# A change to a kernel

A Trainium2 kernel in raw Bass. Each change is traced through the code before it is run; then its result is given, and at the end why.

## The inputs

From the reference program:

~~~python
D_MODEL = 1024
BATCH = 1
SEQ = 512
DEPTH = 2
N_MIXERS = 2
N_NSA_LAYERS = (DEPTH + 1) // 2
N_RG_LAYERS = DEPTH // 2
EPS = 1e-6
NSA_HEADS = 16
NSA_GROUPS = 4
NSA_HPG = NSA_HEADS // NSA_GROUPS
HEAD_DIM = 64
CMP_STRIDE = 16
CMP_BLOCK = 2 * CMP_STRIDE
CMP_HIDDEN = 256
SEL_BLOCK = 64
SEL_TOP_N = 8
WINDOW = 512
Q_BLOCK = 128
N_BRANCH = 3
Q_DIM = NSA_HEADS * HEAD_DIM
KV_DIM = NSA_GROUPS * HEAD_DIM
NSA_IN = Q_DIM + 6 * KV_DIM + N_BRANCH * NSA_HEADS
RNN_WIDTH = 1408
RNN_BLOCKS = 16
RNN_BLOCK_W = RNN_WIDTH // RNN_BLOCKS
CONV_WIDTH = 4
RG_C = 8.0
FFN_HIDDEN = ((8 * D_MODEL // 3 + 255) // 256) * 256
N_ATTN_LAYERS = (DEPTH + 1) // 2
N_RWKV_LAYERS = DEPTH // 2
DA_HEADS = 8
DA_HEAD_DIM = D_MODEL // (2 * DA_HEADS)
DA_QBLOCK = 128
RMS_EPS = 1e-5
RW_HEAD = 64
RW_HEADS = D_MODEL // RW_HEAD
RW_DECAY_LORA = max(32, int(round(1.8 * D_MODEL ** 0.5 / 32)) * 32)
RW_AAA_LORA = max(32, int(round(1.8 * D_MODEL ** 0.5 / 32)) * 32)
RW_GN_EPS = 64e-5
def setup_inputs(seed=0):
    out = dict(first_inputs(seed))
    for name, value in second_inputs(seed + 1).items():
        if name != "x":
            out[name + "_2"] = value
    return out
def setup_inputs(seed=0):
    import zlib
    import numpy as np
    out = dict(_drawn_inputs(seed))
    spreads = {}
    factors = {'nsa_cmp_pos': 3.14,
     'nsa_q_gain': 5.862,
     'nsa_k_gain': 5.378,
     'rg_b_a': 8.0,
     'rg_b_x': 8.0,
     'attn_subln_g_2': 6.655,
     'rw_w1_2': 8.0,
     'rw_w2_2': 8.0,
     'rw_a0_2': 5.053,
     'rw_k_k_2': 7.627,
     'rw_k_a_2': 5.778,
     'rw_lnx_g_2': 21.73,
     'rw_lnx_b_2': 25.229,
     'moe_rg_b_2': 4.776,
     'moe_re_b_2': 6.945}
    for name, (base, spread) in spreads.items():
        noise = np.random.default_rng([zlib.crc32(name.encode()), seed]).standard_normal(out[name].shape)
        drawn = base * np.exp(spread * noise) if base else spread * noise
        out[name] = __import__('jax').numpy.asarray(drawn.astype(out[name].dtype))
    for name, factor in factors.items():
        out[name] = (out[name] * factor).astype(out[name].dtype)
    return out
~~~

## The kernel

This version passes the check below. Parts that the changes do not touch are left out, as marked.

~~~python
import math
from contextlib import ExitStack
import concourse.bass as bass
from concourse import mybir
F32 = mybir.dt.float32
F32R = mybir.dt.float32r
BF16 = mybir.dt.bfloat16
I32 = mybir.dt.int32
U32 = mybir.dt.uint32
P = 128
SEQ = 512
D = 1024
KD = D // P
# ... lines 14 to 16 left out
RNN = 1408
RB = 16
RW = RNN // RB
KR = RNN // P
# ... lines 21 to 28 left out
        self.eng, self.sem, self.n, self.base = eng, sem, 0, None
    def link(self, ins):
        self.n += 1
        ins.then_inc(self.sem, 1)
        self.eng.wait_ge(self.sem, self.n if self.base is None else self.base + self.n)
        return ins
# ... lines 35 to 62 left out
class EarlyWeights:
    def __init__(self, B, name, st, kt, cols, loads, tile=None, head=0, second=False, side="left"):
        self.B, self.head = B, head
# ... lines 66 to 73 left out
        if head:
            self.hi = st.enter_context(B.nc.sbuf_tensor(name + "_h0", [P, head, cols], F32R, side=side))
            self.lo = st.enter_context(B.nc.sbuf_tensor(name + "_l0", [P, head, cols], F32R, side=side))
# ... lines 77 to 83 left out
    def load(self, sp):
        for dst, src in self.loads:
            sp.dma_start(dst, src).then_inc(self.loaded, 16)
        if self.second is not None:
            for dst, src in self.second_loads:
                sp.dma_start(dst, src).then_inc(self.second_loaded, 16)
def dense(B, name, n, tiles, kt, kp, width, loads, x, act_body=None, dve_body=None, unrolled=False, xhi=None, xlo=None, is_split=False, pool_body=None, dve_head=None, norm=None, early=None, sp_tail=None, slots=None, coming=None):
    nc, ACT, ALU = B.nc, B.ACT, B.ALU
    with ExitStack() as st:
# ... lines 93 to 95 left out
        whi = st.enter_context(nc.sbuf_tensor(name + "_whi", [kp, 2, kt, tiles * width], F32R))
        wlo = st.enter_context(nc.sbuf_tensor(name + "_wlo", [kp, 2, kt, tiles * width], F32R))
# ... lines 98 to 101 left out
        ps = st.enter_context(nc.psum_tensor(name + "_ps", [P, 2 * tiles, SEQ], F32))
# ... lines 103 to 117 left out
        def _(sp):
            def load(i, slot, r):
                if early and is_first(i) or ahead and is_second(i):
                    return
                if not first(i):
                    sp.wait_ge(lo_done, i - 1)
                for dst, src in loads(slots[slot], i):
                    sp.dma_start(dst, src).then_inc(w_loaded[slot], 16)
# ... lines 126 to 135 left out
        def _(pe):
            def products(i, slot, r):
# ... lines 138 to 147 left out
                for o, k in order:
# ... lines 149 to 153 left out
                    high, low = whi[:, slot, k, cols], wlo[:, slot, k, cols]
                    if is_first(i) and k < head:
                        high, low = early.hi[:, k, cols], early.lo[:, k, cols]
# ... lines 157 to 210 left out
        def _(dve):
# ... lines 212 to 246 left out
            def split():
                if norm:
                    norm.ready_to_scale(dve)
                    for k in range(kt + 1):
                        if k < kt:
                            norm.scale(dve, k)
                        if k:
                            dve.wait_ge(x_hi_done, k)
                            norm.remainder(k - 1, xlo[:, k - 1], xhi[:, k - 1]).then_inc(x_split, 1)
# ... lines 256 to 262 left out
        last = B.nc.tensor.matmul(out[c * 32:(c + 1) * 32, 0:P], B.ones_d[:, 0:32], src[:, c * P:(c + 1) * P], start=(k == 0), stop=(k == KD - 1))
# ... lines 264 to 266 left out
        last = B.nc.tensor.matmul(out[:, c * P:(c + 1) * P], B.ident[:, 32 * c:32 * c + 1].broadcast_to([P, P]), rows, start=True, stop=True)
    return last
class RmsModulate:
    def __init__(self, B, name, st, gain, layer, part, scaled, rstd, summed_early=False):
        nc = B.nc
        self.summed_early = summed_early
        self.B, self.gain, self.layer, self.part, self.t, self.rstd = B, gain, layer, part, scaled, rstd
        self.coef = st.enter_context(nc.sbuf_tensor(name + "_coef", [P, KD], F32))
        self.ps = st.enter_context(nc.psum_tensor(name + "_ps", [P, SEQ], F32))
# ... lines 276 to 280 left out
    def square(self, act):
        B = self.B
        for k in self.on_act:
            B.nc.scalar.activation(self.t[:, k], B.xT[:, k], B.ACT.Square).then_inc(self.act_squared, 1)
    def square_rest(self, dve):
        B = self.B
# ... lines 287 to 289 left out
        B = self.B
# ... lines 291 to 301 left out
        B = self.B
# ... lines 303 to 305 left out
        B = self.B
# ... lines 307 to 309 left out
        B, ALU = self.B, self.B.ALU
        B.nc.vector.scalar_tensor_tensor(out=self.coef[:], in0=B.modT[:, self.layer, self.part + 1], scalar=1.0,
                                         in1=B.cols(self.gain, self.layer * KD, KD), op0=ALU.add, op1=ALU.mult).then_inc(self.coef_ready, 1)
# ... lines 313 to 319 left out
        B, ALU = self.B, self.B.ALU
        B.nc.vector.scalar_tensor_tensor(out=self.t[:, k], in0=B.xT[:, k], scalar=self.coef[:, k:k + 1], in1=self.ps[:],
                                         op0=ALU.mult, op1=ALU.mult).then_inc(self.scaled, 1)
    def remainder(self, k, xlo, xhi):
        B, ALU = self.B, self.B.ALU
        return B.nc.vector.scalar_tensor_tensor(out=xlo, in0=self.t[:, k], scalar=B.modT[:, self.layer, self.part, k:k + 1],
                                                in1=xhi.bitcast(F32), op0=ALU.add, op1=ALU.subtract)
def constants(B, norm, early):
    nc, A = B.nc, B.A
    ACT, ALU = B.ACT, B.ALU
    with ExitStack() as st:
        ps = st.enter_context(nc.psum_tensor("c_ps", [P, 7, 512], F32))
# ... lines 332 to 340 left out
        B.cmp_mask = st.enter_context(nc.sbuf_tensor("c_cmp_mask", [P, TC, 32], F32))
        B.router_loaded = nc.alloc_semaphore("router_loaded")
        B.ahead_loaded = [nc.alloc_semaphore(f"ahead_loaded{u}") for u in range(AHEAD)]
        B.y_dram = nc.dram_tensor("expert_rows", (ROOM * BLK, D), F32, kind="Internal").ap()
        pool_chain, turned, taken, masks_zero = B.sem("c_pool_chain"), B.sem("c_turned"), B.sem("c_taken"), B.sem("c_masks_zero")
        block = st.enter_context(nc.Block())
        B.vec = {}
# ... lines 348 to 368 left out
        def _(dve):
# ... lines 370 to 378 left out
            for u in range(4):
                dve.wait_ge(turned, u + 1)
                for q in range(2):
                    nc.vector.tensor_copy(B.xT[:, 2 * u + q], ps[:, (2 * u + q) % 4]).then_inc(taken, 1)
# ... lines 383 to 394 left out
        def _(act):
# ... lines 396 to 401 left out
            act.wait_ge(taken, KD)
# ... lines 403 to 434 left out
        def _(pe):
            pe.wait_ge(x_loaded, 16)
            pe.wait_ge(pool_chain, 2)
            for u in range(4):
                if u >= 2:
                    pe.wait_ge(taken, 2 * (u - 1))
# ... lines 441 to 464 left out
            pe.wait_ge(taken, KD)
# ... lines 466 to 469 left out
def add_mixed(B, layer, part, tiles=2):
# ... lines 471 to 477 left out
def ffn(B, layer, next_weights=None):
# ... lines 479 to 482 left out
    with ExitStack() as st:
# ... lines 484 to 492 left out
        early = EarlyWeights(B, f"ffn{layer}_out", st, KF, P, out_loads, out_first, head=KD)
        with ExitStack() as s2:
# ... lines 495 to 497 left out
            gated = s2.enter_context(nc.sbuf_tensor(f"ffn{layer}_silu", [P, 2, SEQ], F32))
# ... lines 499 to 503 left out
            def product(dve, i, slot, ps):
                nc.vector.tensor_tensor(h[:, slot], gated[:, slot], ps[:, 1], ALU.mult).then_inc(h_chain, 1)
                dve.wait_ge(h_chain, i * 2 + 1)
                row = lambda T: T[:, bass.ds(i, 1)].rearrange("p o t -> p (o t)")
                nc.vector.tensor_copy(row(hhi), h[:, slot]).then_inc(h_chain, 1)
# ... lines 509 to 518 left out
def nsa(B):
# ... lines 520 to 531 left out
    with ExitStack() as st:
# ... lines 533 to 540 left out
        early = EarlyWeights(B, "nsa_in", x_scope, KD, 2 * P, loads, head=7)
# ... lines 542 to 561 left out
        with ExitStack() as s2:
            whi_g = s2.enter_context(nc.sbuf_tensor("cp_whi_g", [P, KD, 48], F32R))
            wlo_g = s2.enter_context(nc.sbuf_tensor("cp_wlo_g", [P, KD, 48], F32R))
            gT = s2.enter_context(nc.sbuf_tensor("cp_gT", [48, SEQ], F32))
# ... lines 566 to 568 left out
            w1 = s2.enter_context(nc.sbuf_tensor("cp_w1", [P, 2, 16, 256], F32))
# ... lines 570 to 584 left out
            psH = s2.enter_context(nc.psum_tensor("cp_psH", [P, 2, 2, P], F32))
# ... lines 586 to 594 left out
            turned, v_taken, squared, summed, rooted, root_inverted, q_scaled, inverted = (B.sem("cp_" + s) for s in (
# ... lines 596 to 606 left out
            def _(pe):
# ... lines 608 to 642 left out
                for u in range(12):
                    pe.wait_ge(squared, u + 1)
# ... lines 645 to 683 left out
            def _(act):
                def square(u):
                    nc.scalar.activation(sq[:, u % 4], projT[:, HEADED[u]], ACT.Square).then_inc(squared, 1)
# ... lines 687 to 700 left out
                nc.scalar.activation(gT[:], psT[0:48], ACT.Sigmoid).then_inc(gate_done, 1)
# ... lines 702 to 710 left out
                nc.scalar.activation(ksq[:], psO[:, 0:4 * NC], ACT.Square).then_inc(keys_squared, 1)
# ... lines 712 to 719 left out
            def _(dve):
# ... lines 721 to 764 left out
                for h in range(2):
                    half = slice(h * HD, (h + 1) * HD)
# ... lines 767 to 780 left out
        early = EarlyWeights(B, "nsa_out", st, KD, 256, out_loads, head=KD // 2, second=True)
        nsa_attention(B, projT, kz, kcz, vnat, vcz, gates, ohi, olo, early)
        dense(B, "nsa_out", 4, 2, KD, P, P, out_loads, None, dve_body=add_mixed(B, 0, 2), xhi=ohi, xlo=olo, is_split=True, early=early, slots=(out_first[:], early.second[:]))
def nsa_attention(B, projT, kz, kcz, vnat, vcz, gates, ohi, olo, early):
# ... lines 785 to 792 left out
    with ExitStack() as st:
# ... lines 794 to 797 left out
        sums = sb("sums", [P, KEEP, 2])
# ... lines 799 to 809 left out
        taken = [B.sem(f"na_taken{h}") for h in range(2)]
        valued, hi_taken, out_taken = (B.sem("na_" + s) for s in ("valued", "hi_taken", "out_taken"))
        c_scored, c_shifted, c_exped, c_weighed, c_normed, c_turned, c_taken, c_valued, chain_sem = (
            B.sem("na_c_" + s) for s in ("scored", "shifted", "exped", "weighed", "normed", "turned", "taken", "valued", "chain"))
# ... lines 814 to 818 left out
        def _(sp):
            early.load(sp)
            for r, (layer, part) in enumerate(PARTS):
# ... lines 822 to 825 left out
        def _(pe):
            def scores(v):
# ... lines 828 to 831 left out
                for h in range(2):
                    half = slice(h * HD, (h + 1) * HD)
# ... lines 834 to 847 left out
            def turn(u):
                it, i, b = UNITS[u]
                pe.wait_ge(normed, u + 1)
                for h in range(2):
                    if u:
                        pe.wait_ge(taken[h], u)
# ... lines 854 to 856 left out
            def value(u):
                it, i, b = UNITS[u]
                for h in range(2):
                    pe.wait_ge(taken[h], u + 1)
# ... lines 861 to 877 left out
            def modulation_rows(r):
                pe.wait_ge(m_loaded, 16 * (r + 1))
                if r:
                    pe.wait_ge(m_added, r)
                for k in range(KD):
                    for t in range(4):
                        last = nc.tensor.matmul(psC[t * 32:(t + 1) * 32, 0:256], B.cond[:, k:k + 1].broadcast_to([P, 32]), modw[:, k, t * 256:(t + 1) * 256],
                                                start=(k == 0), stop=(k == KD - 1))
                last.then_inc(m_summed, 1)
# ... lines 887 to 894 left out
            for u in range(U):
# ... lines 896 to 906 left out
                if l == 3:
                    value_blocks(it)
                    if rounds_of[it] > 0:
                        modulation_rows(first_round[it])
# ... lines 911 to 916 left out
        def _(dve):
# ... lines 918 to 941 left out
            def take_turned(u):
# ... lines 943 to 946 left out
                V.tensor_copy(probT[:, u % 2, 1, 0:(i + 1) * P], psT[:, 1, 0:(i + 1) * P]).then_inc(taken[1], 1)
# ... lines 948 to 982 left out
        def _(act):
# ... lines 984 to 1000 left out
            def take_turned(u):
# ... lines 1002 to 1005 left out
                nc.scalar.activation(probT[:, u % 2, 0, 0:(i + 1) * P], psT[:, 0, 0:(i + 1) * P], ACT.Copy).then_inc(taken[0], 1)
# ... lines 1007 to 1036 left out
def rg_lru(B):
# ... lines 1038 to 1040 left out
    PAD = 3
    GROUP = 3
    with ExitStack() as st:
        yhi = st.enter_context(nc.sbuf_tensor("rg_yhi", [P, KR, SEQ], F32R))
        ylo = st.enter_context(nc.sbuf_tensor("rg_ylo", [P, KR, SEQ], F32R))
        came = st.enter_context(nc.sbuf_tensor("rg_came", [P, KD * 2 * P], F32))
        out_loads = lambda w, i: [(w[:, :, :], w_out[:, :, bass.ds(i * P, P)])]
        early = EarlyWeights(B, "rg_out", st, KR, P, out_loads, came[:, 0:KR * P].rearrange("p (k n) -> p k n", k=KR))
        scope = ExitStack()
        gT = scope.enter_context(nc.sbuf_tensor("rg_gT", [P, KR, SEQ], F32))
        conv = scope.enter_context(nc.sbuf_tensor("rg_conv", [P, KR, SEQ], F32))
        inner = scope.enter_context(nc.sbuf_tensor("rg_inner", [P, 2, SEQ], F32))
        decay = scope.enter_context(nc.sbuf_tensor("rg_decay", [P, 2, KR], F32))
        xhi = yhi[:, 0:KD]
        xlo = ylo[:, 0:KD]
        band = scope.enter_context(nc.sbuf_tensor("rg_band", [P, 2, (3 * KR - 2) * P], F32))
        x_scope = ExitStack()
        in_second = x_scope.enter_context(nc.sbuf_tensor("rg_in_w1", [P, KD, 2 * P], F32))
        raw = x_scope.enter_context(nc.sbuf_tensor("rg_raw", [P, 2, PAD + SEQ], F32))
        band_at = lambda t, j: (3 * t - 1 + (j - t + 1)) * P
        pieces = []
        for n in range(RB):
            at = n * RW
            while at < (n + 1) * RW:
                t = at // P
                end = min((t + 1) * P, (n + 1) * RW)
                pieces.append((n, t, at, end))
                at = end
        tanhed, gelued, convolved, conv_chain, cubed, band_zeroed, band_loaded = (
            B.sem("rg_" + s) for s in ("tanhed", "gelued", "convolved", "conv_chain", "cubed", "band_zeroed", "band_loaded"))
        def gelu_tanh(act, i):
            act.wait_ge(cubed, i + 1)
            nc.scalar.activation(inner[:, i % 2], inner[:, i % 2], ACT.Tanh, scale=math.sqrt(2.0 / math.pi)).then_inc(tanhed, 1)
        def gelu_product(dve, i):
            dve.wait_ge(tanhed, i + 1)
# ... lines 1076 to 1081 stand in the diff
            if i >= 2:
                act.wait_ge(gelued, i - 1)
            nc.scalar.activation(inner[:, slot], ps[:, 0], ACT.Square)
            if i >= 2:
                act.wait_ge(convolved, i - 1)
            else:
                act.wait_ge(conv_chain, 1)
            return nc.scalar.activation(raw[:, slot, PAD:], ps[:, 1], ACT.Copy)
        def convolve(dve, i, slot, ps):
# ... lines 1091 to 1104 stand in the diff
            pool.wait_ge(band_zeroed, 1)
            for g, name in enumerate(("rg_w_a", "rg_w_x")):
                for n, t, at, end in pieces:
                    c = band_at(t, t) + n * RW - t * P
                    pool.dma_start(band[at - t * P:end - t * P, g, c:c + RW], A[name][0, n, at - n * RW:end - n * RW, :]).then_inc(band_loaded, 16)
            pool.wait_ge(band_loaded, 16 * 2 * len(pieces))
        def pad(dve):
            nc.vector.memset(raw[:, :, 0:PAD], 0.0).then_inc(conv_chain, 1)
        dense(B, "rg_in", KR, 2, KD, P, P,
              lambda w, i: [(w[:, :, 0:P], w_in[:, :, i * P:(i + 1) * P]),
                            (w[:, :, P:2 * P], w_in[:, :, i * P + RNN:(i + 1) * P + RNN])],
              None, act_body=take, dve_body=convolve, xhi=xhi, xlo=xlo, unrolled=True, norm=RmsModulate(B, "n1_1", x_scope, "norm1_g", 1, 0, gT[:, 0:KD], conv[:, KR - 1]), pool_body=load_band, dve_head=pad, slots=(came[:].rearrange("p (k n) -> p k n", k=KD), in_second[:]))
        x_scope.close()
        with ExitStack() as s2:
            sb = lambda name, shape: s2.enter_context(nc.sbuf_tensor("rga_" + name, shape, F32))
            a = sb("a", [P, 2 * GROUP, SEQ])
            th = sb("th", [P, 2 * GROUP, SEQ])
            ig = sb("ig", [P, GROUP, SEQ])
            q = sb("q", [P, 2, SEQ])
            t = sb("t", [P, 6, KR])
            modw = sb("modw", [P, 2, 2 * D])
            ps = s2.enter_context(nc.psum_tensor("rga_ps", [P, 6, SEQ], F32))
# ... lines 1127 to 1129 left out
            modrow = inner
            ada_w = A["ada_w"][1].rearrange("(k p) n -> p k n", p=P)
            chain_sem, multiplied, gated, tanhed_a, lam_ready, lam_exp, decay_ready = (
                B.sem("rga_" + s) for s in ("chain", "multiplied", "gated", "tanhed", "lam_ready", "lam_exp", "decay_ready"))
            products, decayed, squared, widened, rooted, scanned, y_ready, y_split = (B.sem("rga_" + s) for s in (
                "products", "decayed", "squared", "widened", "rooted", "scanned", "y_ready", "y_split"))
# ... lines 1136 to 1147 stand in the diff
                def modulation_rows(m):
                    k, h = m // 2, m % 2
                    pe.wait_ge(m_loaded[h], 16 * (k + 1))
                    for t in range(4):
                        last = nc.tensor.matmul(ps_m[t * 32:(t + 1) * 32, h], B.cond[:, k:k + 1].broadcast_to([P, 32]), modw[:, h, t * 512:(t + 1) * 512],
                                                start=(k == 0), stop=(k == KD - 1))
                    last.then_inc(m_summed, 1)
                def turn_modulation():
                    pe.wait_ge(m_rowed, 1)
                    pe.wait_ge(gated, 2 * KR)
                    for h in range(2):
                        for j in range(4):
                            last = nc.tensor.transpose(ps[:, h, j * P:(j + 1) * P], modrow[:, h, j * P:(j + 1) * P], B.ident[:])
                    last.then_inc(m_turned, 1)
# ... lines 1162 to 1178 stand in the diff
                gelu_tanh(act, KR - 1)
# ... lines 1180 to 1188 stand in the diff
                def split(group):
                    for j in group:
                        act.wait_ge(y_ready, j + 1)
                        nc.scalar.activation(yhi[:, j], conv[:, j], ACT.Copy).then_inc(y_split, 1)
                for m, group in enumerate(groups):
# ... lines 1194 to 1223 stand in the diff
                            pool.wait_ge(widened, j - 1)
                        nc.gpsimd.tensor_tensor(q[:, j % 2], a[:, j % SL], a[:, j % SL], ALU.mult).then_inc(squared, 1)
            @block.vector
            def _(dve):
                chain = Chain(dve, chain_sem)
# ... lines 1229 to 1234 stand in the diff
                chain.link(nc.vector.reciprocal(t[:, 3], t[:, 3]))
                chain.link(nc.vector.tensor_tensor(t[:, 3], t[:, 3], t[:, 2], ALU.mult))
                chain.link(nc.vector.tensor_tensor(t[:, 4], t[:, 3], t[:, 3], ALU.mult))
                chain.link(nc.vector.tensor_scalar(t[:, 5], t[:, 4], 1.0 / 19.0, None, ALU.mult))
# ... lines 1239 to 1241 left out
                chain.link(nc.vector.tensor_scalar(t[:, 0], t[:, 0], 0.0, 8.0, ALU.max, ALU.mult))
                chain.link(nc.vector.scalar_tensor_tensor(out=decay[:, 0], in0=t[:, 5], scalar=16.0, in1=t[:, 0], op0=ALU.mult, op1=ALU.add))
                nc.vector.tensor_scalar(decay[:, 1], decay[:, 0], -1.0, None, ALU.mult).then_inc(decay_ready, 1)
                def split(group):
# ... lines 1246 to 1257 stand in the diff
                        chain.link(nc.vector.tensor_tensor(conv[:, j], conv[:, j], th[:, j % SL], ALU.mult))
# ... lines 1259 to 1265 stand in the diff
                    nc.vector.tensor_tensor(B.modT[:, 1, 2 + 2 * h:4 + 2 * h].rearrange("p a (h j) -> p (a h) j", j=4),
                                            ps[:, h].rearrange("p (j t x) -> p t j x", t=4, x=32)[:, :, :, 0],
                                            B.cols("ada_b", (8 + 2 * h) * KD, 2 * KD).rearrange("p (t j) -> p t j", j=4), ALU.add)
        scope.close()
        dense(B, "rg_out", KD, 1, KR, P, P,
              out_loads, None, dve_body=add_mixed(B, 1, 2, tiles=1), xhi=yhi, xlo=ylo, is_split=True, early=early)
ALPHA = (2 * 2) ** 0.25
def add_deepnorm(B):
    nc, ALU = B.nc, B.ALU
    def body(dve, i, slot, ps):
# ... lines 1276 to 1302 left out
def diff_attention(B, early_in, right):
# ... lines 1304 to 1307 left out
    N = KD * TC
    LAST = TC - 1
    with ExitStack() as st:
# ... lines 1311 to 1313 left out
        early = EarlyWeights(B, "da_out", st, KD, 256, out_loads, head=KD // 2)
        with ExitStack() as s2:
# ... lines 1316 to 1318 left out
            dense(B, "da_in", 12, 2, KD, P, P, qkv_loads(B), B.xT, early=early_in, slots=(early_in.w[:], odd[:]),
                  act_body=lambda i, slot, ps: nc.scalar.activation(projT[:, bass.ds(i * 2, 2)], ps, ACT.Copy, scale=SC if i < 4 else 1.0),
# ... lines 1321 to 1330 left out
            scored, maxed, exped, combined, turned, taken, valued, o_taken, squared, v_turned, v_taken = (B.sem("da_" + x) for x in (
                "scored", "maxed", "exped", "combined", "turned", "taken", "valued", "o_taken", "squared", "v_turned", "v_taken"))
# ... lines 1333 to 1342 left out
            def _(sp):
                early.load(sp)
# ... lines 1345 to 1349 left out
            def _(pe):
                def scores(v):
# ... lines 1352 to 1354 left out
                    for c in range(2):
                        h = slice(c * HD, (c + 1) * HD)
# ... lines 1357 to 1370 left out
                def turn(u):
                    pe.wait_ge(combined, u + 1)
                    if u >= 2:
                        pe.wait_ge(taken, u - 1)
# ... lines 1375 to 1377 left out
                def value(u):
                    n, i = u // TC, u % TC
                    pe.wait_ge(taken, u + 1)
# ... lines 1381 to 1415 left out
            def _(act):
# ... lines 1417 to 1428 left out
                def square(n):
# ... lines 1430 to 1432 left out
                    nc.scalar.activation(sq[:], onat[:, n], ACT.Square).then_inc(squared, 1)
                def root(half):
                    act.wait_ge(varied, half + 1)
                    part = slice(16 * half, 16 * half + 16)
# ... lines 1437 to 1444 left out
                for u in range(N):
# ... lines 1446 to 1451 left out
                    nc.scalar.activation(diffT[:, u % 2, 0:keys(u)], psT[:, u % 2, 0:keys(u)], ACT.Copy).then_inc(taken, 1)
# ... lines 1453 to 1466 left out
            def _(dve):
# ... lines 1468 to 1483 left out
                def sum_squares(n):
                    dve.wait_ge(squared, n + 1)
                    nc.vector.tensor_reduce(ssq[:, TC * n:TC * (n + 1)], sq[:], mybir.AxisListType.X, ALU.add).then_inc(summed, 1)
                def variances(half):
                    part = slice(16 * half, 16 * half + 16)
# ... lines 1489 to 1492 left out
                def factors(half):
                    part = slice(16 * half, 16 * half + 16)
# ... lines 1495 to 1540 left out
        B.ahead = [units[:, u] for u in range(AHEAD)]
        dense(B, "da_out", KD // 2, 2, KD, P, P,
              out_loads, None, dve_body=add_deepnorm(B), xhi=ohi, xlo=olo, is_split=True, early=early, sp_tail=lambda sp: ask_gate_and_up(B, sp, 0, B.ahead))
def norm_moe(B, layer, gain, bias, mixer=None):
    nc, A, ACT, ALU = B.nc, B.A, B.ACT, B.ALU
    N = f"moe{layer}_"
# ... lines 1547 to 1549 left out
    with ExitStack() as st:
# ... lines 1551 to 1555 left out
        with ExitStack() as s2:
# ... lines 1557 to 1564 left out
            before = sb(s2, "before", [P, P])
# ... lines 1566 to 1586 left out
            ps = s2.enter_context(nc.psum_tensor(N + "ps", [P, 8, 512], F32))
# ... lines 1588 to 1592 left out
            summed, mean_taken, averaged, centred, squared, varied, rooted, inverted, spreaded = (B.sem(N + s) for s in (
# ... lines 1594 to 1628 left out
            def _(sp):
                w_gu, w_down = A["moe_w_gu_2"], A["moe_w_down_2"]
                def load(u, e):
                    part = u % PARTS
                    if part == 2:
                        place = unit(u).rearrange("p (a m) n -> p a (m n)", a=2)
                        rows = w_down[layer][bass.ds(e, 1)].rearrange("o (a p m) n -> p (o a) (m n)", a=2, p=P)
                    else:
                        place = unit(u).rearrange("p k n -> p (k n)")
                        rows = w_gu[layer][bass.ds(e, 1), part * HID:(part + 1) * HID].rearrange("o (p k) n -> p (o k n)", p=P)
                    sp.dma_start(place, rows).then_inc(loaded[u % UNITS], 16)
# ... lines 1640 to 1661 left out
            def _(pe):
# ... lines 1663 to 1667 left out
                for k in range(KD):
                    pe.wait_ge(squared, k + 1)
# ... lines 1670 to 1700 left out
                nc.tensor.matmul(psR, before[:], both, start=True, stop=True).then_inc(ranked, 1)
# ... lines 1702 to 1752 left out
            def _(act):
                act.wait_ge(summed, 1)
                nc.scalar.activation(mean, psM[:, 0:P], ACT.Copy).then_inc(mean_taken, 1)
                for k in range(KD):
# ... lines 1757 to 1759 left out
                    nc.scalar.activation(sq[k % 2], B.xT[:, k], ACT.Square).then_inc(squared, 1)
# ... lines 1761 to 1917 left out
def combine_and_store(B, N, y_dram, dest, gate):
    nc, ACT, ALU = B.nc, B.ACT, B.ALU
    with ExitStack() as st:
# ... lines 1921 to 1925 left out
        ps = st.enter_context(nc.psum_tensor(N + "e_ps", [P, TC, D], F32))
        got = [[B.sem(f"{N}e_got{k}{c}") for c in range(TC)] for k in range(2)]
        rows_loaded, ident_ready, diag_ready, weighed, summed, centre_ready, squared, rooted, inverted, gained, scaled, biased, x_ordered, finished, stored = (
            B.sem(N + "e_" + x) for x in ("rows_loaded", "ident_ready", "diag_ready", "weighed", "summed", "centre_ready", "squared", "rooted", "inverted", "gained", "scaled", "biased", "x_ordered", "finished", "stored"))
        block = st.enter_context(nc.Block())
        one = lambda T, c: T[:, c:c + 1]
# ... lines 1932 to 1972 left out
        def _(act):
# ... lines 1974 to 1976 left out
            for c in range(TC):
                act.wait_ge(centre_ready, c + 1)
                if c:
                    act.wait_ge(squared, c)
                nc.scalar.activation(sq[:], yg[:, 1, c], ACT.Square, bias=one(less, c), accum_out=one(spare, c)).then_inc(squared, 1)
                act.wait_ge(squared, c + 1)
# ... lines 1983 to 1988 left out
        def _(dve):
# ... lines 1990 to 2002 left out
            def finish(c, parts):
                dve.wait_ge(rooted, c + 1)
                nc.vector.reciprocal(one(rstd, c), one(root, c)).then_inc(inverted, 1)
                if c < TC - 1:
                    return
                dve.wait_ge(inverted, c + 1)
                dve.wait_ge(gained, c + 1)
                n = D // parts
                for h in range(parts):
                    cols = slice(h * n, (h + 1) * n)
                    nc.vector.scalar_tensor_tensor(out=done[:, c, cols], in0=done[:, c, cols], scalar=one(rstd, c), in1=bias[:, cols], op0=ALU.mult, op1=ALU.add).then_inc(finished, 1)
# ... lines 2014 to 2023 left out
def rwkv_operands(B, dest, gate, AR, K, Bt, Vn, bonus, scale, l_dram, xt_dram, x_dram):
# ... lines 2025 to 2032 left out
    with ExitStack() as st:
# ... lines 2034 to 2055 left out
        ps = st.enter_context(nc.psum_tensor("ro_ps", [P, 8, SEQ], F32))
# ... lines 2057 to 2065 left out
        keyed, k_taken, squared, summed, rooted, inverted, spread = (B.sem("ro_" + x) for x in (
            "keyed", "k_taken", "squared", "summed", "rooted", "inverted", "spread"))
        differed, exped, bonused, bonus_summed, bonus_ready, r_taken, b_decayed, finished, decayed = (B.sem("ro_" + x) for x in (
# ... lines 2069 to 2082 left out
        x_taken, weighed, joined, centre_ready, row_squared, row_rooted, row_inverted, shift_ready, scaled, scaled_rest, turned, normed = (
            B.sem("ro_ln_" + x) for x in ("x_taken", "weighed", "joined", "centre_ready", "squared", "rooted", "inverted",
                                          "shift_ready", "scaled", "scaled_rest", "turned", "normed"))
        one = lambda T, c: T[:, c:c + 1]
        at = lambda c: slice(c * P, (c + 1) * P)
# ... lines 2088 to 2126 left out
        def _(pe):
            def inner(q):
                psH, weights = ((psHa, a1), (psHw, w1))[q]
# ... lines 2130 to 2362 left out
        def _(dve):
# ... lines 2364 to 2429 left out
            def finish(u):
                dve.wait_ge(spread, u + 1)
                link(nc.vector.tensor_tensor(At[:, u], At[:, u], psB[:, u % 2], ALU.mult))
                dve.wait_ge(b_decayed, u + 1)
                nc.vector.tensor_tensor(Bt[:, u], Bt[:, u], At[:, u], ALU.mult)
                nc.vector.scalar_tensor_tensor(out=At[:, u], in0=At[:, u], scalar=-1.0, in1=e2[:, u % 2], op0=ALU.mult, op1=ALU.mult).then_inc(finished, 1)
# ... lines 2436 to 2510 left out
        Bt = sb(st, "B", [P, KD, SEQ])
# ... lines 2512 to 2530 left out
        early = EarlyWeights(B, "rw_out", st, KD, 256, out_loads, tile=quarters(Bt)[:, 0], head=KD // 2)
        B.ahead = [AR[:, u].rearrange("p (k a) n -> p k (a n)", a=2) for u in range(AHEAD)]
# ... lines 2533 to 2535 left out
def rwkv_result(B, AR, K, Vn, bonus, mixed_g, g_w1, ohi, olo, early):
# ... lines 2537 to 2541 left out
    with ExitStack() as st:
        sb = lambda name, shape: st.enter_context(nc.sbuf_tensor("rwy_" + name, shape, F32))
        sums, rstd, gain = sb("sums", [P, 2, KD, NCH]), sb("rstd", [P, KD, NCH]), sb("gain", [P, KD, HD])
        sq = sb("sq", [P, 2, NCH, HD])
        w2, hid = sb("w2", [RP, 2, D]), sb("hid", [RP, 2, SEQ])
        ps = st.enter_context(nc.psum_tensor("rwy_ps", [P, 4, SEQ], F32))
        psO = st.enter_context(nc.psum_tensor("rwy_psO", [P, 2, SEQ], F32))
        psH = st.enter_context(nc.psum_tensor("rwy_psH", [RP, 2, SEQ], F32))
        sem = lambda name: B.sem("rwy_" + name)
        w2_loaded, gain_loaded, hidden, activated, produced, gate_taken = sem("w2_loaded"), sem("gain_loaded"), sem("hidden"), sem("activated"), sem("produced"), sem("gate_taken")
        summed, centred, squared, varied, rooted, chain_sem = sem("summed"), sem("centred"), sem("squared"), sem("varied"), sem("rooted"), sem("chain")
# ... lines 2553 to 2740 left out
def wkv(B, AR, K, Bt, Vn, scale, l_dram, xt_dram, x_dram, bonus, mixed_g, tmp, g_w1):
    nc, ACT, ALU = B.nc, B.ACT, B.ALU
    A, R = 0, 1
    PQ, N = 4, 2 * NCH
# ... lines 2745 to 2761 left out
        ps = st.enter_context(nc.psum_tensor("wkv_ps", [P, 8, SEQ], F32))
        sem = lambda name: B.sem("wkv_" + name)
# ... lines 2764 to 2989 left out
    B = Build()
    B.nc, B.A, B.out = nc, A, out
    B.ACT, B.ALU = mybir.ActivationFunctionType, mybir.AluOpType
    held = []
    def sem(name):
        held.append(nc.alloc_semaphore(name))
        return held[-1]
    B.sem = sem
# ... lines 2998 to 3001 left out
    B.recycle = recycle
# ... lines 3003 to 3017 left out
    B.upper_copies = ("nsa_q_gain", "nsa_k_gain")
    B.vector_rows = [t0, t1, t2, t3, [flat("ada_b")]]
    def cols(name, start=0, n=None):
        name = {"q_gain": "nsa_q_gain", "k_gain": "nsa_k_gain"}.get(name, name)
        tile, at, count = B.vec[name]
        n = count if n is None else n
        return B.vecT[:, tile * P + at + start:tile * P + at + start + n]
    B.cols = cols
    B.gate_col = lambda layer, part, k: B.modT[:, layer, part, bass.ds(k, 1)]
# ... lines 3027 to 3029 left out
        B.xT = sb("xT", [P, KD, SEQ])
        B.ident = sb("ident", [P, P])
        B.ones_d = sb("ones_d", [P, P])
        B.ones_p = sb("ones_p", [P, P])
        B.ones = sb("ones", [P, P])
        B.head_mean = sb("head_mean", [P, P])
        B.causal = sb("causal", [P, P])
        B.ident_b = sb("ident_b", [P, P], BF16)
        B.causal_b = sb("causal_b", [P, P], BF16)
        B.cmp_mask_b = sb("cmp_mask_b", [P, TC, 32], BF16)
        B.half_in = sb("half_in", [P, 12, 24])
        B.half_out = B.ident[0:24, 0:24].rearrange("r (u h) -> r u h", h=2).unsqueeze(3).broadcast_to([24, 12, 2, HD])
        B.vecT = sb("vecT", [P, NV * P])
        B.cond = sb("cond", [P, KD])
        B.modT = sb("modT", [P, 2, 6, KD])
        B.wr = sb("wr", [P, 2, KD, GROUPS + EXPERTS])
        B.br = sb("br", [1, 2, GROUPS + EXPERTS])
        B.eps_rms = sb("eps_rms", [P, 1])
        B.eps_ln = sb("eps_ln", [P, 1])
        B.eps_gn = sb("eps_gn", [P, 1])
# ... lines 3050 to 3080 left out
~~~

## The check

Each version is built for the chip and then run in the instruction-level simulator with its race detector on. The run must end, and the outputs must be finite and agree with the reference within bounds. A version can fail by a data race, a semaphore race, a deadlock, NaN or inf, wrong values, a read of memory that it has not written, or a refusal by the build. The simulator fills memory that was never written with NaN and refuses most reads of bytes that still belong to an earlier tile. The race detector takes semaphore waits and drains, with what follows from them, as order. Queue order serves between TensorE's matmuls and transposes, except in the row-tile case below; on another engine it does not order a compute instruction's write after an earlier compute instruction's read, whatever the distance. It also counts as data races, when nothing orders them, two engines on one PSUM bank and 32-partition quadrant, reads included; two matmuls from different row tiles of one tiling mode into one bank and quadrant; and two Pool instructions in which different Q7 cores both read or both write the same 16 partitions, the cores being counted from each operand's start partition. A wait on an engine's compute instruction covers its earlier compute instructions. Most reads of SBUF or PSUM bytes last written under another tensor's name are refused, padding included.

## Change 1, to the kernel above

~~~diff
--- before.py
+++ after.py
@@ -1076,6 +1076,14 @@
             nc.vector.scalar_tensor_tensor(out=gT[:, i], in0=inner[:, i % 2], scalar=1.0, in1=gT[:, i], op0=ALU.add, op1=ALU.mult).then_inc(gelued, 1)
         def take(i, slot, ps):
             act = nc.scalar
+            if i == KR - 1:
+                act.wait_ge(convolved, i - 1)
+                taken = nc.scalar.activation(raw[:, slot, PAD:], ps[:, 1], ACT.Copy)
+                gelu_tanh(act, i - 1)
+                nc.scalar.activation(gT[:, i], ps[:, 0], ACT.Copy)
+                act.wait_ge(gelued, i - 1)
+                nc.scalar.activation(inner[:, slot], ps[:, 0], ACT.Square)
+                return taken
             if i >= 1:
                 gelu_tanh(act, i - 1)
             nc.scalar.activation(gT[:, i], ps[:, 0], ACT.Copy)
@@ -1091,14 +1099,18 @@
             def link(k, ins):
                 ins.then_inc(conv_chain, 1)
                 dve.wait_ge(conv_chain, i * 4 + (k + 2))
-            if i >= 1:
+            if 1 <= i < KR - 1:
                 gelu_product(dve, i - 1)
             tap = lambda s: raw[:, slot, s:s + SEQ]
             link(0, nc.vector.tensor_scalar(conv[:, i], tap(0), B.cols("rg_conv_w", i, 1), B.cols("rg_conv_b", i, 1), ALU.mult, ALU.add))
             for s in (1, 2):
                 link(s, nc.vector.scalar_tensor_tensor(out=conv[:, i], in0=tap(s), scalar=B.cols("rg_conv_w", i + s * KR, 1), in1=conv[:, i], op0=ALU.mult, op1=ALU.add))
             nc.vector.scalar_tensor_tensor(out=conv[:, i], in0=tap(3), scalar=B.cols("rg_conv_w", i + 3 * KR, 1), in1=conv[:, i], op0=ALU.mult, op1=ALU.add).then_inc(convolved, 1)
-            link(3, nc.vector.tensor_scalar(inner[:, slot], inner[:, slot], 0.044715, 1.0, ALU.mult, ALU.add))
+            if i < KR - 1:
+                gelu_cube(dve, i, slot)
+        def gelu_cube(dve, i, slot):
+            nc.vector.tensor_scalar(inner[:, slot], inner[:, slot], 0.044715, 1.0, ALU.mult, ALU.add).then_inc(conv_chain, 1)
+            dve.wait_ge(conv_chain, i * 4 + 5)
             nc.vector.tensor_tensor(inner[:, slot], inner[:, slot], gT[:, i], ALU.mult).then_inc(cubed, 1)
         def load_band(pool):
             nc.gpsimd.memset(band[:], 0.0).then_inc(band_zeroed, 1)
@@ -1136,12 +1148,20 @@
             groups = [range(0, 3), range(3, 6), range(6, 9), range(9, KR)]
             block = s2.enter_context(nc.Block())
             SL = 2 * GROUP
+            TOP, BOTTOM = slice(0, P // 2), slice(P // 2, P)
+            rows_asked = lambda j: 2 * KD if j == KR - 1 else j + (j + 1) // 2
+            def rows_meet(j):
+                before, behind = j * P % RW, RW - (j + 1) * P % RW
+                meet = before <= P // 2 and behind <= P // 2
+                assert meet or (RW - before <= 32 and RW - behind <= 32)
+                return meet
             @block.sync
             def _(sp):
-                early.load(sp)
                 for m in range(2 * KD):
                     if m >= 2:
                         sp.wait_ge(m_summed, m - 1)
+                    if m == 2:
+                        early.load(sp)
                     sp.dma_start(modw[:, m % 2], ada_w[:, m // 2, (1 + m % 2) * 2 * D:(2 + m % 2) * 2 * D]).then_inc(m_loaded[m % 2], 16)
             @block.tensor
             def _(pe):
@@ -1162,17 +1182,26 @@
                 for j in range(KR):
                     if j >= 3:
                         pe.wait_ge(gated, 2 * (j - 2))
-                    near = [u for u in (j - 1, j, j + 1) if 0 <= u < KR]
+                    into = lambda g: ps[:, 2 * (j % 3) + g]
+                    weights = lambda g, u: band[:, g, band_at(u, j):band_at(u, j) + P]
                     for g in range(2):
-                        for u in near:
-                            at = band_at(u, j)
-                            last = nc.tensor.matmul(ps[:, 2 * (j % 3) + g], band[:, g, at:at + P], conv[:, u], start=(u == near[0]), stop=(u == near[-1]))
-                        last.then_inc(multiplied, 1)
-                    if 3 <= j < KR - 1:
-                        modulation_rows(2 * (j - 3))
-                        modulation_rows(2 * (j - 3) + 1)
-                for m in range(2 * (KR - 4), 2 * KD):
-                    modulation_rows(m)
+                        nc.tensor.matmul(into(g), weights(g, j), conv[:, j], start=True, stop=False)
+                    if j in (0, KR - 1):
+                        u = 1 if j == 0 else j - 1
+                        for g in range(2):
+                            last = nc.tensor.matmul(into(g), weights(g, u), conv[:, u], start=False, stop=True)
+                    elif rows_meet(j):
+                        for g in range(2):
+                            nc.tensor.matmul(into(g), weights(g, j - 1)[BOTTOM], conv[BOTTOM, j - 1], start=False, stop=(g == 1))
+                            last = nc.tensor.matmul(into(1 - g), weights(1 - g, j + 1)[TOP], conv[TOP, j + 1], start=False, stop=(g == 1))
+                    else:
+                        for g in range(2):
+                            nc.tensor.matmul(into(g)[0:32], weights(g, j - 1)[:, 0:32], conv[:, j - 1], start=False, stop=True)
+                            last = nc.tensor.matmul(into(g)[P - 32:P], weights(g, j + 1)[:, P - 32:P], conv[:, j + 1], start=False, stop=True)
+                    last.then_inc(multiplied, 1)
+                    if j:
+                        for m in range(rows_asked(j - 1), rows_asked(j)):
+                            modulation_rows(m)
                 turn_modulation()
             @block.scalar
             def _(act):
@@ -1180,9 +1209,11 @@
                 act.wait_ge(lam_ready, 1)
                 nc.scalar.activation(t[:, 2], t[:, 1], ACT.Exp, scale=-1.0).then_inc(lam_exp, 1)
                 act.wait_ge(decay_ready, 1)
-                def finish(group):
+                def decays(group):
+                    act.wait_ge(tanhed_a, group[-1] + 1)
                     for j in group:
                         nc.scalar.activation(a[:, j % SL], a[:, j % SL], ACT.Exp, scale=decay[:, 1, j:j + 1]).then_inc(decayed, 1)
+                def roots(group):
                     for j in group:
                         act.wait_ge(widened, j + 1)
                         nc.scalar.activation(th[:, j % SL], th[:, j % SL], ACT.Sqrt).then_inc(rooted, 1)
@@ -1194,30 +1225,34 @@
                     for j in group:
                         if j >= SL:
                             act.wait_ge(scanned, j - SL + 1)
-                        act.wait_ge(multiplied, 2 * j + 1)
+                        act.wait_ge(multiplied, j + 1)
                         nc.scalar.activation(a[:, j % SL], ps[:, 2 * (j % 3)], ACT.Sigmoid, bias=B.cols("rg_b_a", j, 1)).then_inc(gated, 1)
-                        act.wait_ge(multiplied, 2 * j + 2)
                         if j >= GROUP:
                             act.wait_ge(products, j - GROUP + 1)
                         nc.scalar.activation(ig[:, j % GROUP], ps[:, 2 * (j % 3) + 1], ACT.Sigmoid, bias=B.cols("rg_b_x", j, 1)).then_inc(gated, 1)
                         act.wait_ge(gated, 2 * j + 1)
                         nc.scalar.activation(th[:, j % SL], a[:, j % SL], ACT.Tanh, scale=decay[:, 0, j:j + 1]).then_inc(tanhed_a, 1)
-                    act.wait_ge(tanhed_a, group[-1] + 1)
+                    if m >= 2:
+                        split(groups[m - 2])
                     if m:
-                        split(groups[m - 1])
-                    finish(group)
+                        roots(groups[m - 1])
+                    decays(group)
                 act.wait_ge(m_summed, 2 * KD)
                 act.wait_ge(tanhed, KR)
                 act.wait_ge(gelued, KR)
                 nc.scalar.activation(modrow[:], ps_m[:], ACT.Copy).then_inc(m_rowed, 1)
+                roots(groups[-1])
+                split(groups[-2])
                 split(groups[-1])
             @block.gpsimd
             def _(pool):
                 for group in groups:
                     for j in group:
                         pool.wait_ge(gated, 2 * j + 2)
-                        pool.wait_ge(multiplied, min(2 * (j + 2), 2 * KR))
+                        pool.wait_ge(multiplied, min(j + 2, KR))
                         nc.gpsimd.tensor_tensor(conv[:, j], ig[:, j % GROUP], conv[:, j], ALU.mult).then_inc(products, 1)
+                    if group is groups[-1]:
+                        break
                     for j in group:
                         pool.wait_ge(decayed, j + 1)
                         if j >= 2:
@@ -1229,6 +1264,8 @@
                 lam = B.cols("rg_lam")
                 chain.link(nc.vector.tensor_scalar(t[:, 0], lam, -1.0, None, ALU.mult))
                 nc.vector.tensor_tensor(t[:, 1], t[:, 0], lam, ALU.max).then_inc(lam_ready, 1)
+                gelu_product(dve, KR - 2)
+                gelu_cube(dve, KR - 1, (KR - 1) % 2)
                 gelu_product(dve, KR - 1)
                 dve.wait_ge(lam_exp, 1)
                 chain.link(nc.vector.tensor_scalar(t[:, 3], t[:, 2], 2.0, None, ALU.add))
@@ -1246,12 +1283,7 @@
                     for j in group:
                         dve.wait_ge(y_split, j + 1)
                         nc.vector.tensor_tensor(ylo[:, j], conv[:, j], yhi[:, j].bitcast(F32), ALU.subtract)
-                for m, group in enumerate(groups):
-                    if m:
-                        split(groups[m - 1])
-                    for j in group:
-                        dve.wait_ge(squared, j + 1)
-                        nc.vector.scalar_tensor_tensor(out=th[:, j % SL], in0=q[:, j % 2], scalar=1.0, in1=th[:, j % SL], op0=ALU.add, op1=ALU.mult).then_inc(widened, 1)
+                def scans(group):
                     for j in group:
                         dve.wait_ge(rooted, j + 1)
                         dve.wait_ge(products, j + 1)
@@ -1259,7 +1291,22 @@
                         nc.vector.tensor_tensor_scan(conv[:, j], a[:, j % SL], conv[:, j], 0.0, ALU.mult, ALU.add).then_inc(scanned, 1)
                         dve.wait_ge(scanned, j + 1)
                         nc.vector.scalar_tensor_tensor(out=conv[:, j], in0=conv[:, j], scalar=0.5, in1=gT[:, j], op0=ALU.mult, op1=ALU.mult).then_inc(y_ready, 1)
+                for m, group in enumerate(groups):
+                    if m:
+                        scans(groups[m - 1])
+                    if m >= 2:
+                        split(groups[m - 2])
+                    if group is groups[-1]:
+                        for j in group:
+                            dve.wait_ge(decayed, j + 1)
+                            dve.wait_ge(widened, j - 1)
+                            nc.vector.tensor_tensor(q[:, j % 2], a[:, j % SL], a[:, j % SL], ALU.mult).then_inc(squared, 1)
+                    for j in group:
+                        dve.wait_ge(squared, j + 1)
+                        nc.vector.scalar_tensor_tensor(out=th[:, j % SL], in0=q[:, j % 2], scalar=1.0, in1=th[:, j % SL], op0=ALU.add, op1=ALU.mult).then_inc(widened, 1)
+                scans(groups[-1])
                 dve.wait_ge(y_ready, KR)
+                split(groups[-2])
                 split(groups[-1])
                 dve.wait_ge(m_turned, 1)
                 for h in range(2):
~~~

### Trace

1. Hunks in order.
- `take`: for i = 10 the `raw` copy is issued first and returned; Tanh(9), the `gT[:, 10]` copy and the Square into `inner[:, 0]` follow.
- `convolve`: `gelu_product(9)` and the cube of 10 leave the loop; `gelu_cube` is factored out (`conv_chain`, `cubed`).
- New helpers `TOP`, `BOTTOM`, `rows_asked`, `rows_meet`; `early.load` moves to m == 2.
- PE: new matmul shapes into `ps` banks 2(j%3)+g; `multiplied` rises once per j; `modulation_rows` is rescheduled.
- ACT: `finish` becomes `decays` and `roots`; new `multiplied` counts; `split` and `roots` are delayed.
- Pool: `multiplied` wait rescaled; the squares of the last group are dropped.
- DVE: `gelu_product(9)` and `gelu_cube(10)` move into the second block; `scans` is delayed; the last squares run here.

2. `rows_meet`, with RW = 88, as (before, behind). j=1: (40, 8); j=2: (80, 56); j=3: (32, 16); j=4: (72, 64); j=5: (24, 24); j=6: (64, 72); j=7: (16, 32); j=8: (56, 80); j=9: (8, 40). Odd j meet. For even j, 88−before and 88−behind are (8, 32), (16, 24), (24, 16), (32, 8), all at most 32, so the assert holds.

3. Values. When rows meet, the contributing rows of tile j−1 are its last `before` ≤ 64 rows, inside `BOTTOM`, and those of tile j+1 are its first `behind` ≤ 64 rows, inside `TOP`. Otherwise the outputs fed by j−1 are the first 88−before ≤ 32 partitions and those fed by j+1 the last 88−behind ≤ 32. Each bank first gets a 128-partition `start=True` matmul, which sets the bits on all quadrants and all 512 columns, so every `start=False` matmul adds. The sums are complete.

4. Operand legality. `weights(g, j - 1)[BOTTOM]` and `conv[BOTTOM, j - 1]` both start at partition 64. `into(g)[P - 32:P]` starts at partition 96, one of the tile positions 0/32/64/96 that the Trainium skill page "TensorE: Matmul & The Clock Gate" lists. `band_at(0, 1)` = 128 and `band_at(10, 9)` = 29·128 lie inside 31·128 columns.

5. The meeting branch, run for j = 1, where `into(0)` is bank 2 and `into(1)` is bank 3 of `ps`. Issue order:
- M1: full rows into bank 2, start. M2: full rows into bank 3, start.
- g=0: M3 `into(0)`, rows 64–127, into bank 2. M4 `into(1 - g)`, rows 0–63, into bank 3.
- g=1: M5 `into(1)`, rows 64–127, into bank 3. M6 `into(0)`, rows 0–63, into bank 2.
All four half-row matmuls have K = 64 and write all 128 output partitions, hence all four quadrants.

6. Question: do two different row tiles of one tiling mode write one bank and quadrant with no semaphore between them? M4 uses row tile 0–63 and M5, issued directly after it, uses row tile 64–127; both write bank 3. M3 and M6 form the same pair on bank 2. Between M3 and M6 the printed loop has no `wait_ge` and no `then_inc`; the only increment is `last.then_inc(multiplied, 1)` after M6. The crossing of g keeps M3/M4 and M5/M6 on different banks, but it puts M4 and M5 together on bank 3. The Trainium skill page "PSUM — Partial Sum Buffer" states that different row tiles may not access one bank at once, that software must synchronise them, and that such writes raised a collision error or gave wrong sums. The check's rules say that queue order does not serve across row tiles and count this pair as a race. The race is certain at j = 1, and again at j = 3, 5, 7, 9.

7. The other branch (j = 2) uses all 128 rows, with outputs on partitions 0–31 and 96–127. These are different column tiles and quadrants of one row tile, which queue order covers.

8. Earlier code, in `rg_in`. For i = 10 the returned instruction is the `raw` copy, and `convolve(10)` now reads only `raw` and writes `conv[:, 10]`, so that signal suffices. The copy waits `convolved` ≥ 9, after the taps of i = 8 read slot 0. Tanh(9) waits `cubed` ≥ 10, given by `convolve(9)`. The Square into `inner[:, 0]` waits `gelued` ≥ 9, given by `gelu_product(8)` in `convolve(9)`. The trailing `gT[:, 10]` copy and Square carry no increment; their readers are in the next block, and the lines that end the `dense` block are left out.

9. `conv_chain`: `pad` gives 1 and each i ≤ 9 gives 4, total 41. `convolve(10)` adds three, 44, with waits 42, 43, 44. The moved `gelu_cube(10)` makes 45 and waits 10·4+5 = 45. `gelu_product(9)` waits `tanhed` ≥ 10, reached in `take(10)`. ACT's `gelu_tanh(act, KR - 1)` waits `cubed` ≥ 11, which DVE gives after `lam_ready` with no dependence on ACT's later work. `gelued` reaches 11 as the `modrow` copy needs.

10. `rows_asked` for j = 0…10: 0, 2, 3, 5, 6, 8, 9, 11, 12, 14, 16. The ranges cover m = 0…15 once each in order, so `m_summed` ends at 16. SP's wait `m_summed` ≥ m−1 is met by PE's row m−2, which needs only load m−2.

11. `multiplied` ≥ j+1 now follows all matmuls of both banks, and matmuls complete in order. Pool overwrites `conv[:, j]` after `multiplied` ≥ min(j+2, 11), after its last PE reader, tile j+1.

12. Deadlock test. ACT at m=2 waits `scanned` ≥ 1…3 for j = 6…8. DVE runs `scans(g0)` at m=1, needing `rooted` 1…3 from `roots(g0)`, issued in ACT's m=1, which needs `widened` 1…3 from DVE's m=0. ACT at m=3 waits `scanned` ≥ 4, 5 from `scans(g1)`, whose roots were issued at m=2. Pool's squares of g1 wait `widened` ≥ 2, 3, 4; the fourth comes after `scans(g0)`, which depends on none of them. The `modrow` copy precedes `roots(groups[-1])` and needs `m_summed` = 16, which needs only `gated` ≥ 16. No cycle appears.

13. Last squares on DVE: j = 9 waits `decayed` ≥ 10 and `widened` ≥ 8 before writing `q[:, 1]`; j = 10 waits `widened` ≥ 9 before `q[:, 0]`, last read by the widening of j = 8. That wait also places Pool's nine `squared` increments before DVE's second; the first follows the widening of j = 8, which waited `squared` ≥ 9. Counts 10 and 11 are unambiguous.

14. Weighing. Counts, values and waits close in steps 2–4 and 7–13. The fault of step 6 rests on printed lines, does not depend on the schedule, and is met at j = 1 of the gate matmuls: M4 and M5 on bank 3 from row tiles 0–63 and 64–127. The remaining uncertainty is a build refusal of a half-row or partition-96 operand, which step 4 found legal. The forecast is a data race, a PSUM bank conflict between row tiles.

Verdict before the run: it fails with a data race (chance of passing: 12 in 100).

### Result

The version failed with a data race.

~~~text
PsumBankConflict: PSUM bank conflict (core 0): PE WRITE(rga_ps) and the earlier PE WRITE(rga_ps) both use PSUM bank 3, partitions 0-31, and nothing orders them: the earlier instruction is PE instruction #4470 and engine PE is only synchronized with PE instructions through #4462. PSUM collision: two Tensor Engine matmuls from different row tiles (stationary operands at SBUF partitions 0 and 64, tiling mode 64x128) write the same PSUM bank quadrant (partitions 0-127 and 0-127) without ordering. The PE array runs different row tiles of one tiling mode concurrently; on trn2 this is NRT error 1004 (PSUM_COLLISION) at 4 or more fp32 columns per matmul and silently wrong sums at 1-2 columns.
Prior Instruction I-6826 :  PE Matmult out=[dt.float32@rga_ps_set+1536:[[3072, 128], [1, 512]]] in=[dt.float32@rg_conv_set+1024:[[5632, 64], [1, 512]], dt.float32@rg_band_set+4608:[[7936, 64], [1, 128]]] start_tensor_calc=False stop_tensor_calc=False tile_size=(64, 128) tile_position=(0, 0) 
Current Instruction I-6827 :  PE Matmult out=[dt.float32@rga_ps_set+1536:[[3072, 128], [1, 512]]] in=[dt.float32@rg_conv_set+360448:[[5632, 64], [1, 512]], dt.float32@rg_band_set+512000:[[7936, 64], [1, 128]]] start_tensor_calc=False stop_tensor_calc=True tile_size=(64, 128) tile_position=(64, 0) 
~~~

## Trying a fix

Step 6 found this. I-6826 is M4 at tile position (0, 0) and I-6827 is M5 at (64, 0), both on `rga_ps` bank 3. A repair that keeps these four matmuls as they are must order M3 before M6 and M4 before M5; one semaphore wait after M4 covers both pairs.

~~~diff
--- before.py
+++ after.py
@@ -1144,6 +1144,6 @@
             chain_sem, multiplied, gated, tanhed_a, lam_ready, lam_exp, decay_ready = (
                 B.sem("rga_" + s) for s in ("chain", "multiplied", "gated", "tanhed", "lam_ready", "lam_exp", "decay_ready"))
-            products, decayed, squared, widened, rooted, scanned, y_ready, y_split = (B.sem("rga_" + s) for s in (
-                "products", "decayed", "squared", "widened", "rooted", "scanned", "y_ready", "y_split"))
+            products, decayed, squared, widened, rooted, scanned, y_ready, y_split, crossed = (B.sem("rga_" + s) for s in (
+                "products", "decayed", "squared", "widened", "rooted", "scanned", "y_ready", "y_split", "crossed"))
             groups = [range(0, 3), range(3, 6), range(6, 9), range(9, KR)]
             block = s2.enter_context(nc.Block())
@@ -1195,4 +1195,7 @@
                             nc.tensor.matmul(into(g), weights(g, j - 1)[BOTTOM], conv[BOTTOM, j - 1], start=False, stop=(g == 1))
                             last = nc.tensor.matmul(into(1 - g), weights(1 - g, j + 1)[TOP], conv[TOP, j + 1], start=False, stop=(g == 1))
+                            if g == 0:
+                                last.then_inc(crossed, 1)
+                                pe.wait_ge(crossed, (j + 1) // 2)
                     else:
                         for g in range(2):
~~~

M4 raises `crossed` and PE waits for it before M5, so both same-bank pairs are ordered, while each pair left concurrent uses different banks. The meeting tiles 1, 3, 5, 7, 9 wait for 1 to 5, matching one increment each. `multiplied` keeps its counts. The new risks are one more semaphore in the budget and a later fault that the first one hid, such as in the trailing writes of `take`; neither seems likely. Chance of passing: 81 in 100.

The patched version stopped with an error in the simulator.

~~~text
RuntimeError: Attempt to read from psum tensor rga_ps but that data is in the middle of an accumulation group. 
~~~

### A second try, on top of the first

The first fault is gone: the bank conflict no longer shows, and another that it hid does. The message names `rga_ps` but no instruction or partition. At j = 2, `rows_meet` is false. The own-tile matmul opens a group on all 128 partitions with `stop=False`; the two edge matmuls close only 0–31 and 96–127. Partitions 32–95 stay open when ACT reads the bank after `multiplied`. Change 1's 32-wide edges set this off; the same occurs at j = 4, 6, 8. Tiles that meet close with full-width matmuls. A repair can open and close every quadrant. Two 64-wide edge matmuls can open the halves, their extra columns being zeros of `band`, and the full own-tile matmul can close both, with no extra instruction.

~~~diff
--- before.py
+++ after.py
@@ -1185,6 +1185,7 @@
                     into = lambda g: ps[:, 2 * (j % 3) + g]
                     weights = lambda g, u: band[:, g, band_at(u, j):band_at(u, j) + P]
-                    for g in range(2):
-                        nc.tensor.matmul(into(g), weights(g, j), conv[:, j], start=True, stop=False)
+                    if j in (0, KR - 1) or rows_meet(j):
+                        for g in range(2):
+                            nc.tensor.matmul(into(g), weights(g, j), conv[:, j], start=True, stop=False)
                     if j in (0, KR - 1):
                         u = 1 if j == 0 else j - 1
@@ -1200,6 +1201,8 @@
                     else:
                         for g in range(2):
-                            nc.tensor.matmul(into(g)[0:32], weights(g, j - 1)[:, 0:32], conv[:, j - 1], start=False, stop=True)
-                            last = nc.tensor.matmul(into(g)[P - 32:P], weights(g, j + 1)[:, P - 32:P], conv[:, j + 1], start=False, stop=True)
+                            nc.tensor.matmul(into(g)[TOP], weights(g, j - 1)[:, TOP], conv[:, j - 1], start=True, stop=False)
+                            nc.tensor.matmul(into(g)[BOTTOM], weights(g, j + 1)[:, BOTTOM], conv[:, j + 1], start=True, stop=False)
+                        for g in range(2):
+                            last = nc.tensor.matmul(into(g), weights(g, j), conv[:, j], start=False, stop=True)
                     last.then_inc(multiplied, 1)
                     if j:
~~~

Each half is opened once on its own two quadrants, so neither start clears the other's bits, and the full matmul adds and closes all four. All these matmuls use 128 rows, so queue order serves. `modulation_rows` already opens groups by quadrant in one bank. The new risk is that the simulator rejects one closing matmul over two groups; a later fault may also have been hidden so far. Chance of passing: 82 in 100.

The patched version passed the check.

The run confirms both tries together; the patched version was not run on a chip. The patch cures the race. It gives up the overlap between the g = 0 and g = 1 half-row pairs, and the 32-wide edge matmuls, now 64 wide. The second message named no tile or reader, so j = 2 and ACT are inferred from the code. The first forecast called a hidden fault unlikely, yet one showed.

## Why change 1 failed

Two rules decide the case. Different row tiles of one tiling mode must not write one bank and quadrant at once, and software must order them: the message and the Trainium skill page "PSUM — Partial Sum Buffer" agree. The original kernel used all 128 rows in every gate matmul, so queue order sufficed.

The second rule is the simulator's: in this kernel it refuses a read of PSUM data that a `stop=False` matmul opened and no later `stop=True` on its bank and quadrant has closed. A stop on some quadrants does not close the others, as the code and the second run indicate. Before the change, the last matmul of each sum covered the full output and carried `stop=(u == near[-1])`, so nothing stayed open.

A chip would be harmed by the race: at 512 fp32 columns both sources give error 1004. The missing stop is different. The same page says that setting `last_mm` has no observable effect on hardware, so the open group is a fault of the check's accounting and not of the sums. The second try therefore only satisfies the check; the semaphore of the first is what a chip needs.

The trace in hindsight. Step 6 decided the case. Its second pair, M3 and M6 on bank 2, was not reported; the patched version orders it with the same `crossed` wait. The build doubt of step 14 is settled, since the version built with half-row and partition-96 operands. Steps 3 and 7 followed the written bits and queue order of the other branch but did not ask whether each quadrant gets a `stop=True`; the first try showed that fault. Step 8 left the block end of `dense` to left-out lines; the patched version keeps that code, so the check accepts it.

To carry over. When a change slices matmul operands to partition halves such as `TOP` and `BOTTOM`, list the matmuls in issue order with row tile and bank, across loop trips too. Every two that write one bank and quadrant from different row tiles of one tiling mode need an order that the check accepts, such as a wait before the second on an increment by the first or by a matmul issued between them; the increment on M4 serves M3 in this way. When it slices outputs, check as well, for the simulator, that each quadrant opened with `stop=False` is closed by a `stop=True` before it is read.
